# A change to a kernel

A Trainium2 kernel in raw Bass. Each change is traced through the code before it is run; then its result is given, and at the end why.

## The inputs

From the reference program:

~~~python
D_MODEL = 1024
BATCH = 1
SEQ = 256
DEPTH = 1
HEAD_DIM = 64
ATT_WIDTH = D_MODEL // 2
RWKV_WIDTH = D_MODEL - ATT_WIDTH
ATT_HEADS = ATT_WIDTH // HEAD_DIM
RWKV_HEADS = RWKV_WIDTH // HEAD_DIM
MIX_WIDTH = ATT_WIDTH + RWKV_WIDTH
DILATED_PATTERNS = ((128, 1), (512, 4), (2048, 16))
DECAY_LORA = 64
AAA_LORA = 64
GATE_LORA = 128
SHIFT_WIDTH = 3 * RWKV_WIDTH + DECAY_LORA + AAA_LORA + GATE_LORA
IN_WIDTH = 3 * ATT_WIDTH + SHIFT_WIDTH
PEER_N_KEYS = 128
PEER_N_EXPERTS = PEER_N_KEYS * PEER_N_KEYS
PEER_HEADS = 8
PEER_KEY_DIM = 256
PEER_TOPK = 16
PEER_TOKEN_BLOCK = 128
NORM_EPS = 1e-6
LNX_EPS = 64e-5
MASK_VALUE = -1e30
DEPTH_2 = 2
ROPE_THETA = 10000.0
GM_HEADS = D_MODEL // 2 // HEAD_DIM
GM_CHUNK = 128
NSA_HEADS = D_MODEL // 2 // HEAD_DIM
NSA_KV = NSA_HEADS // 4
NSA_HPG = NSA_HEADS // NSA_KV
CMP_LEN = 32
CMP_STRIDE = 16
SEL_BLOCK = 64
SEL_TOPN = 8
WINDOW = 512
Q_BLOCK = 128
POOL_WIDTH = D_MODEL // 2
POOL_WINDOWS = (2, 4, 8, 16)
S5_GROUP_CH = 16
def setup_inputs(seed=0):
    out = dict(first_inputs(seed))
    for name, value in second_inputs(seed + 1).items():
        if name != "x":
            out[name + "_2"] = value
    return out
def setup_inputs(seed=0):
    import zlib
    import numpy as np
    out = dict(_drawn_inputs(seed))
    spreads = {}
    factors = {'norm1_g': 2.911,
     'q_norm_g': 8.0,
     'k_norm_g': 8.0,
     'w_decay_up': 5.082,
     'k_k': 3.239,
     'lnx_g': 5.521,
     'lnx_b': 31.437,
     'norm2_g': 7.29}
    for name, (base, spread) in spreads.items():
        noise = np.random.default_rng([zlib.crc32(name.encode()), seed]).standard_normal(out[name].shape)
        drawn = base * np.exp(spread * noise) if base else spread * noise
        out[name] = __import__('jax').numpy.asarray(drawn.astype(out[name].dtype))
    for name, factor in factors.items():
        out[name] = (out[name] * factor).astype(out[name].dtype)
    return out
~~~

## The kernel

This version passes the check below. Parts that the changes do not touch are left out, as marked.

~~~python
from contextlib import ExitStack, contextmanager
import numpy as np
import concourse.bass as bass
from concourse import mybir
F32 = mybir.dt.float32
F32R = mybir.dt.float32r
U32 = mybir.dt.uint32
ACT = mybir.ActivationFunctionType
ALU = mybir.AluOpType
AXX = mybir.AxisListType.X
P = 128
S = 256
# ... lines 13 to 68 left out
        after = (j > i) if d == 0 else (j < i)
# ... lines 70 to 92 left out
def build(nc, A):
    with ExitStack() as ctx:
# ... lines 95 to 217 left out
        def mean_square(pe, squared, summed):
            for k in range(KT):
                pe.wait_ge(squared, k + 1)
                last = nc.tensor.matmul(ps[:, 7, 0:S], mat("ones"), sq[:, k, :], start=(k == 0), stop=(k == KT - 1))
            last.then_inc(summed, 1)
        def take_rstd(dve, summed, scaled, root, inverted):
            dve.wait_ge(summed, 1)
            nc.vector.tensor_scalar(rstd[:, :], ps[:, 7, 0:S], 1.0 / D, NORM_EPS, ALU.mult, ALU.add).then_inc(scaled, 1)
            dve.wait_ge(root, 1)
            nc.vector.reciprocal(rstd[:, :], rstd[:, :]).then_inc(inverted, 1)
            dve.wait_ge(inverted, 1)
        cs = sb("cs", [P, KT])
        with ExitStack() as tmp, stage() as (block, (c_ready, columns, v, squared, summed, scaled, root, inverted, vecs_in,
                                                     x_in, mats_in, *_)):
            acc = sb("acc", [P, T_ADA // KT, D], where=tmp)
            first = take(T_ADA)
            @block.sync
            def _(sp):
                for i in range(RING):
                    sp.dma_start(ring[:, i, :], A["stream"][i]).then_inc(loaded[i], 16)
                sp.dma_start(xT[:, :, :], A["xT"].rearrange("(k p) t -> p k t", p=P)).then_inc(x_in, 16)
                refill(sp, first, T_ADA)
            @block.scalar
            def _(act):
                act.dma_start(vecs[:, :], A["vecs"]).then_inc(vecs_in, 16)
                act.dma_start(mats[:, :, :], A["mats"].rearrange("m p n -> p m n")).then_inc(mats_in, 16)
                act.wait_ge(vecs_in, 16)
                nc.scalar.activation(cs[:, :], vec_all("c"), ACT.Silu).then_inc(c_ready, 1)
                act.wait_ge(x_in, 16)
                for k in range(KT):
                    nc.scalar.activation(sq[:, k, :], xT[:, k, :], ACT.Square).then_inc(squared, 1)
                act.wait_ge(scaled, 1)
                nc.scalar.activation(rstd[:, :], rstd[:, :], ACT.Sqrt).then_inc(root, 1)
                for n in range(AHEAD):
                    high(act, T_ADA + n)
            @block.vector
            def _(dve):
                dve.wait_ge(c_ready, 1)
                for i in range(T_ADA):
                    total, k, slot = acc[:, i // KT, :], i % KT, i % RING
                    if i == T_ADA - 3:
                        dve.wait_ge(summed, 1)
                        nc.vector.tensor_scalar(rstd[:, :], ps[:, 7, 0:S], 1.0 / D, NORM_EPS, ALU.mult, ALU.add
                                                ).then_inc(scaled, 1)
                    dve.wait_ge(loaded[slot], 16 * (i // RING + 1))
                    if k == 0:
                        nc.vector.tensor_scalar(total, ring[:, slot, :], cs[:, 0:1], None, ALU.mult
                                                ).then_inc(tiles_freed, 1)
                    else:
                        dve.wait_ge(tiles_freed, i)
                        nc.vector.scalar_tensor_tensor(total, ring[:, slot, :], cs[:, k:k + 1], total, ALU.mult,
                                                       ALU.add).then_inc(tiles_freed, 1)
                dve.wait_ge(root, 1)
                nc.vector.reciprocal(rstd[:, :], rstd[:, :]).then_inc(inverted, 1)
                low(dve, T_ADA)
                dve.wait_ge(columns, 1)
                nc.vector.tensor_tensor(mod[:, 0:T_ADA], ps[:, 0, 0:T_ADA], vec_all("ada_b")[:, 0:T_ADA], ALU.add
                                        ).then_inc(v, 1)
                dve.wait_ge(v, 1)
                nc.vector.scalar_tensor_tensor(gs[:, 0, :], mod[:, 8:16], 1.0, vec_all("norm1_g"), ALU.add, ALU.mult)
                low(dve, T_ADA + 1)
            @block.tensor
            def _(pe):
                def column(u):
                    pe.wait_ge(tiles_freed, KT * (u + 1))
                    for j in range(KT):
                        last = nc.tensor.matmul(ps[:, 0, u * KT + j:u * KT + j + 1], acc[:, u, j * P:(j + 1) * P],
                                                mat("ones")[:, 0:1], start=True, stop=True)
                    return last
                pe.wait_ge(mats_in, 16)
                mean_square(pe, squared, summed)
                column(0)
                column(1).then_inc(columns, 1)
        late_in = [sem(f"late_in{i}") for i in range(LATE_RING)]
        late_scaled, late_used, late_first = sem("late_scaled"), sem("late_used"), sem("late_first")
        late = ExitStack()
        def late_load(sp, i):
            if i >= LATE_RING:
                sp.wait_ge(late_used, i - LATE_RING + 1)
            sp.dma_start(late_ring[:, i % LATE_RING, :], A["ada_late"][i]).then_inc(late_in[i % LATE_RING], 16)
# ... lines 298 to 305 stand in the diff
            k, slot = i % KT, i % LATE_RING
            total = late_acc[:, i // KT, :]
            pool.wait_ge(late_scaled, i + 1)
            if k == 0:
                pool.sem_inc(late_used, 1)
            else:
                pool.wait_ge(late_used, i)
                nc.gpsimd.tensor_tensor(total, total, late_ring[:, slot, :], ALU.add).then_inc(late_used, 1)
        def late_column(pe, u):
            pe.wait_ge(late_used, KT * (u + 1))
            for j in range(KT):
                last = nc.tensor.matmul(ps[:, 7, u * KT + j:u * KT + j + 1], late_acc[:, u, j * P:(j + 1) * P],
                                        mat("ones")[:, 0:1], start=True, stop=True)
            return last
        def project(count, src, evacuate, tok_count=0, tok_evacuate=None, gain=None, copies=False, norm=None, keep=False,
                    stats=False, late_count=0):
            with ExitStack() as tmp, stage() as (block, (bank_free, src_high, src_low, squared, summed, scaled, root,
                                                         inverted, low_copied, normed, shifting, written, *_)):
                first = take(tok_count + count)
                low_part = sb(f"low_part{first}", [P, 2, S], where=tmp)
                whole = None if copies else sb(f"whole{first}", [P, 2, S], where=tmp)
                total = tok_count + count
                splits = min(total, TOTAL - AHEAD - first)
                def bank(i):
                    return i - tok_count + tok_count // 2
                @block.sync
                def _(sp):
                    if late_count:
                        for i in range(total):
                            refill(sp, first + i, 1)
                            if i < late_count:
                                late_load(sp, i)
                    else:
                        refill(sp, first, total)
                if late_count:
                    @block.gpsimd
                    def _(pool):
                        for i in range(late_count):
                            late_add(pool, i)
                @block.scalar
                def _(act):
                    if norm:
                        for k in range(KT):
                            act.wait_ge(normed, k + 1)
                            if keep:
                                nc.scalar.activation(srch[:, k, :], src[:, k, :], ACT.Copy).then_inc(src_high, 1)
                            else:
                                nc.scalar.activation(srch[:, k, :], src[:, k, :], ACT.Identity, bias=norm[1](k)
                                                     ).then_inc(src_high, 1)
                    else:
                        split_high(act, src, gain, src_high)
                    if gain:
                        for k in range(KT):
                            nc.scalar.activation(sq[:, k, :], src[:, k, :], ACT.Square).then_inc(squared, 1)
                        high(act, first + AHEAD)
                        act.wait_ge(scaled, 1)
                        nc.scalar.activation(rstd[:, :], rstd[:, :], ACT.Sqrt).then_inc(root, 1)
                    elif not tok_count:
                        high(act, first + AHEAD)
                    def square(k):
                        act.wait_ge(written, k + 1)
                        nc.scalar.activation(sq[:, k, :], xT[:, k, :], ACT.Square).then_inc(squared, 1)
                    def copy_low(i, turns=0):
                        act.wait_ge(tiles_used, turns * RING + (split_no(first + i) + 1))
                        b = bank(i) % 2
                        nc.scalar.activation(low_part[:, b, :], ps[:, b, S:2 * S], ACT.Copy).then_inc(low_copied, 1)
                    for i in range(tok_count):
                        high(act, first + AHEAD + i)
                        if i < late_count:
                            late_scale(act, i)
                    begin = tok_count
                    if not tok_count:
                        copy_low(0)
                        begin = 1
                    turns = 0 if late_count else (splits - begin) // RING
                    if turns >= 2:
                        with act.Fori(0, turns) as g:
                            for u in range(RING):
                                high(act, first + AHEAD + begin + u, g)
                                copy_low(begin + u, g)
                    else:
                        turns = 0
                    for i in range(begin + turns * RING, total):
                        if i < splits:
                            high(act, first + AHEAD + i)
                        copy_low(i)
                        if i < late_count:
                            late_scale(act, i)
                        if stats and i >= 2:
                            square(i - 2)
# ... lines 396 to 2136 left out
~~~

## The check

Each version is built for the chip and then run in the instruction-level simulator with its race detector on. The run must end, and the outputs must be finite and agree with the reference within bounds. A version can fail by a data race, a semaphore race, a deadlock, NaN or inf, wrong values, a read of memory that it has not written, or a refusal by the build. The simulator fills memory that was never written with NaN and refuses most reads of bytes that still belong to an earlier tile. The race detector takes semaphore waits and drains, with what follows from them, as order. Queue order serves between TensorE's matmuls and transposes, except in the row-tile case below; on another engine it does not order a compute instruction's write after an earlier compute instruction's read, whatever the distance. It also counts as data races, when nothing orders them, two engines on one PSUM bank and 32-partition quadrant, reads included; two matmuls from different row tiles of one tiling mode into one bank and quadrant; and two Pool instructions in which different Q7 cores both read or both write the same 16 partitions, the cores being counted from each operand's start partition. A wait on an engine's compute instruction covers its earlier compute instructions. Most reads of SBUF or PSUM bytes last written under another tensor's name are refused, padding included.

## Change 1, to the kernel above

~~~diff
--- before.py
+++ after.py
@@ -298,8 +298,6 @@
         def late_scale(act, i):
             k, slot = i % KT, i % LATE_RING
             act.wait_ge(late_in[slot], 16 * (i // LATE_RING + 1))
-            if k == 0 and i:
-                act.wait_ge(late_used, i)
             dst = late_ring[:, slot, :] if k else late_acc[:, i // KT, :]
             nc.scalar.activation(dst, late_ring[:, slot, :], ACT.Copy, scale=cs[:, k:k + 1]).then_inc(late_scaled, 1)
         def late_add(pool, i):
~~~

### Trace

1. The diff has one hunk, in `late_scale`. It deletes `if k == 0 and i: act.wait_ge(late_used, i)`. The code touched is ScalarE's scaling of every eighth late tile (i = 8, 16, 24, with KT = 1024/128 = 8). The buffers are `late_ring` and `late_acc`, and the semaphores are `late_in`, `late_scaled` and `late_used`. No shape, bank or operand changes.

2. First question: does the removed wait protect the bytes that ScalarE writes at i = 8? There `dst = late_acc[:, i // KT, :]` is `late_acc[:, 1, :]`. Adds 1 to 7 on Pool use `late_acc[:, 0, :]`. These are different columns of the accumulator, so the new early write does not meet add 7. At i = 16 and 24 the columns are 2 and 3, also fresh. The input is guarded by `act.wait_ge(late_in[slot], ...)`. That suspicion closes on `total = late_acc[:, i // KT, :]`.

3. Next, the count of `late_used`. At i = 0 Pool waits for `late_scaled` 1 and runs `pool.sem_inc(late_used, 1)`, giving 1. At i = 1 it waits for `late_scaled` 2 and `late_used` 1, then the add raises the count to 2 on completion. This continues to i = 7, where Pool waits for `late_scaled` 8 and `late_used` 7, issues the add, and completion gives 8.

4. At i = 8 Pool executes only `pool.wait_ge(late_scaled, i + 1)`, that is 9, followed by `pool.sem_inc(late_used, 1)`. There is no `wait_ge(late_used, 8)` in the `k == 0` branch. The increment is a bare sequencer operation, with no engine instruction behind it. The Trainium skill's PSUM page says a sequencer instruction waits only for earlier instructions to be dispatched, not to complete. The increment at i = 8 therefore needs some other order behind add 7.

5. Before the change that order came through ScalarE. `late_scale(8)` waited for `late_used` 8, which only the completion of add 7 could supply. Its activation then raised `late_scaled` to 9, and Pool's `sem_inc` followed. After the change, scale 8 needs only its load and ScalarE's queue. `late_scaled` can reach 9 while add 7 is running or has just been issued.

6. Can tile 8 be loaded that early? `late_load(8)` waits for `late_used >= 8 - LATE_RING + 1`. With a ring of 2 that is 7, met once add 6 is done; with 4 it is 5. Only a ring of 1 would demand 8 and restore the order. `LATE_RING` itself is in the lines left out, but `late_ring[:, i % LATE_RING, :]` and the list of `late_in` semaphores describe a ring of several slots. The load does not restore the order for any ring of two or more.

7. Who waits at that value? `late_column(pe, 0)` has `pe.wait_ge(late_used, KT * (u + 1))`, which is 8. The value 8 can now be made by `sem_inc` of i = 8 on top of 7, with add 7 unfinished. `late_load(7 + LATE_RING)` also waits for 8, and this one is inside the same stage. Two unordered increments, add 7's completion and the bare one, can meet that wait. The same holds at 16 (add 15 against `sem_inc` 16).

8. Consequence for data: if the bare increment comes first, sync may issue the DMA into slot `7 % LATE_RING`, the slot add 7 reads through `late_ring[:, slot, :]`. That is a data race, but it exists only because the semaphore wait was met by the wrong increment. Pool's add 9 waits for 9, which needs both increments, so Pool's own chain stays sound.

9. Deadlock check: only a wait is removed, and every increment remains. Totals after n late tiles are still n in `late_scaled` and in `late_used`, so nothing hangs. Build legality is untouched. The call's `late_count` is left out; the deleted branch acts only for counts above 8, and `late_acc[:, i // KT, :]` with `late_column`'s index `u` points to several columns.

10. Ranking: the unordered pair of increments on `late_used` around 8 comes first, and it exists on every schedule as a missing order. The overwrite of the ring slot under add 7 is its follow-on. Values would probably agree in simulation if timing is kind, but the race detector should object. The forecast is a semaphore race on `late_used`, with a data race on `late_ring` as the second possibility.

Verdict before the run: it fails with a semaphore race (chance of passing: 5 in 100).

### Result

The version failed with a semaphore race.

~~~text
SemaphoreRace: Pool (I-391) increments semaphore 199:late_used from 8 to 9 and is not ordered after SP (I-314)'s wait for it >= 8, which can be met by Pool (I-389) (incremented it to 8) and also by this update: on hardware the wait may pass after either.
~~~

## Trying a fix

Steps 4 and 7 found this fault: Pool I-391 is the bare `sem_inc` at i = 8, I-389 add 7, and SP I-314 the wait in `late_load`. The repair can order each bare increment after the preceding add's completion; Pool can wait there without holding ScalarE.

~~~diff
--- before.py
+++ after.py
@@ -306,4 +306,6 @@
             pool.wait_ge(late_scaled, i + 1)
             if k == 0:
+                if i:
+                    pool.wait_ge(late_used, i)
                 pool.sem_inc(late_used, 1)
             else:
~~~

Pool's increment at i = 8 now follows the completion of add 7, so it is ordered after all eight increments that SP's wait counts; 16 and 24 follow alike. No cycle arises, because add 7 never needs a later increment. ScalarE's early scale writes a fresh `late_acc` column, and its ring slot is reloaded only after Pool has seen `late_scaled`. The remaining risk is an unprinted use of `late_acc` or of its bytes, which seems small. Chance of passing: 93 in 100.

The patched version passed the check.

The run confirms that ordering each bare increment after the preceding add is enough for the check; the patched version was not run on a chip. It cures the fault: a count of 8 now implies that add 7 has completed. ScalarE may still scale tile 8 before that add ends, as the deletion allowed. Pool gives up only raising the count early at i = 8, 16 and 24.

## Why change 1 failed

An increment that a wait did not count but could also be met by is safe only if it is ordered after the wait or after the increments which that wait counted; the check's message applies this rule. Before the change, `act.wait_ge(late_used, i)` in `late_scale` gave the second order.

A chip could be harmed: SP could reload slot `7 % LATE_RING` while add 7 reads it (not run).

The trace in hindsight. The forecast was right. Steps 4, 5 and 7 decided it and hold. Step 6 inferred a ring of several slots, as `LATE_RING` is left out; the message bears that out, because with a ring of 1 the increment at i = 8 would follow SP's wait for 8. Step 9 likewise inferred a `late_count` above 8; the increment from 8 to 9 confirms that, while the case at 16 still rests on the left-out count. The follow-on, the overwrite of the ring slot in step 8, is closed in the patched version by the same wait on Pool.

To carry over. When a wait is deleted on one engine, check whether it also held back an increment on another engine through a chain of semaphores. For every wait that does not count it but could also be met by it, each increment, bare or on completion, needs an order after that wait or after the increments which the wait counted; a bare one does not get it by standing behind an engine instruction in the same queue.
